# A change to a kernel

A Trainium2 kernel in raw Bass. Each change is traced through the code before it is run; then its result is given, and at the end why.

## The inputs

From the reference program:

~~~python
D_MODEL = 1024
BATCH = 1
SEQ = 256
DEPTH = 2
D_MIX = D_MODEL
CONV_CH = D_MIX // 2
SGU_CH = D_MIX - CONV_CH
CONV_GROUPS = 8
SGU_HEADS = 4
SGU_HEAD_DIM = SGU_CH // SGU_HEADS
CONV_WIDTH = 31
CHUNK = 128
D_IN = 2 * CONV_CH + 2 * SGU_CH
D_FF = 2816
N_EXPERTS = 8
TOP_K = 2
N_DENSE = (DEPTH + 1) // 2
N_MOE = DEPTH // 2
EPS = 1e-6
DEPTH_2 = 1
N_META = 16
BLOCK = 128
PAD = BLOCK - N_META
HEAD_DIM = 64
SB_HEADS = 8
SB_WIDTH = SB_HEADS * HEAD_DIM
SWA_Q_HEADS = 16
SWA_KV_HEADS = 2
SWA_GROUP = SWA_Q_HEADS // SWA_KV_HEADS
SWA_WIDTH = SWA_Q_HEADS * HEAD_DIM
SWA_KV_WIDTH = SWA_KV_HEADS * HEAD_DIM
WINDOW = 128
ROPE_THETA = 10000.0
RMS_EPS = 1e-6
SPLITS = (SB_WIDTH, SB_WIDTH, SB_WIDTH, SWA_WIDTH, SWA_KV_WIDTH, SWA_KV_WIDTH, SB_WIDTH, SWA_WIDTH, D_MODEL, D_MODEL)
IN_COLS = sum(SPLITS)
_drawn_inputs = setup_inputs
def setup_inputs(seed=0):
    out = dict(first_inputs(seed))
    for name, value in second_inputs(seed + 1).items():
        if name != "x":
            out[name + "_2"] = value
    return out
def setup_inputs(seed=0):
    import zlib
    import numpy as np
    out = dict(_drawn_inputs(seed))
    spreads = {}
    factors = {'conv_nb': 3.478,
     'sgu_nb': 3.863,
     'norm_gain_2': 7.977,
     'attn_sinks_2': 8.0,
     'final_norm_gain_2': 2.707}
    for name, (base, spread) in spreads.items():
        noise = np.random.default_rng([zlib.crc32(name.encode()), seed]).standard_normal(out[name].shape)
        drawn = base * np.exp(spread * noise) if base else spread * noise
        out[name] = __import__('jax').numpy.asarray(drawn.astype(out[name].dtype))
    for name, factor in factors.items():
        out[name] = (out[name] * factor).astype(out[name].dtype)
    return out
~~~

## The kernel

This version passes the check below. Parts that the changes do not touch are left out, as marked.

~~~python
import numpy as np
import concourse.bass as bass
from concourse import mybir
F32 = mybir.dt.float32
F32R = mybir.dt.float32r
BF16 = mybir.dt.bfloat16
I32 = mybir.dt.int32
ALU = mybir.AluOpType
ACT = mybir.ActivationFunctionType
AX = mybir.AxisListType
P = 128
T = 256
NB = T // P
D = 1024
KT = D // P
# ... lines 16 to 21 left out
FT = FF // P
NE = 8
EPS = 1e-6
ITEMS = NE + (2 * T) // (P + 1)
NEG = -1e30
RAWS, SPLITS = 4, 3
SLOT = 3072
MIX_CHUNKS = 12
FFN_CHUNKS = 24
GW = 704
TW = 352
LAYER_CHUNKS = MIX_CHUNKS + FFN_CHUNKS
MOE0 = LAYER_CHUNKS + MIX_CHUNKS
SLOTB = 2560
BCH_IN, BCH_SB, BCH_SW, BCH_OUT = 20, 2, 4, 4
Q2W = 320
META = 16
HD = 64
# ... lines 40 to 43 left out
O_SBQ, O_SBK, O_SBV, O_SWQ = 0, 512, 1024, 1536
# ... lines 45 to 50 left out
    ident = np.eye(P)
    iota = np.tile(i[None, :], (P, 1))
    small = np.concatenate([ident, iota], 1)
# ... lines 54 to 63 left out
    before = (i[:, None] < i[None, :]).astype(float)
# ... lines 65 to 73 left out
    half = HD // 2
# ... lines 75 to 85 left out
def model_program(nc, a, out):
# ... lines 87 to 102 left out
    highb = place("highb", [P, SPLITS, SLOTB], F32R, curb)
    lowb = place("lowb", [P, SPLITS, SLOTB], F32R, curb)
    spare = curb
    x = place("x", [P, NB, D], F32)
    xT_hi = place("xT_hi", [P, KT, T], F32R)
    xT_lo = place("xT_lo", [P, KT, T], F32R)
    gain = place("gain", [P, D], F32)
    small = place("small", [P, 2 * P], F32)
    ident, iota = small[:, 0:P], small[:, P:2 * P]
    eps = place("eps", [P, 1], F32)
    sumsq = place("sumsq", [P, NB], F32)
    std = place("std", [P, NB], F32)
    rstd = place("rstd", [P, NB], F32)
# ... lines 116 to 121 left out
    xn = nc.alloc_sbuf_tensor_at("xn", [P, NB, D], F32, offset=R0)
# ... lines 123 to 150 left out
    hT_hi = place("hT_hi", [P, FT, T], F32R, cur)
    hT_lo = place("hT_lo", [P, FT, T], F32R, cur)
# ... lines 153 to 167 left out
    before, ones = croute[:, 0:P], croute[:, P:2 * P]
# ... lines 169 to 183 left out
    which = place("which", [P, 3, NE], F32, cur)
# ... lines 185 to 235 left out
    ps = nc.alloc_psum_tensor("ps", [P, 8, 512], F32)
    TP = (4, 5)
    DOWN = (6, 7, 0, 1)
    def f(t):
        return t.bitcast(F32)
    def sem(name):
        return nc.alloc_semaphore(name)
    w_landed = [sem(f"w_landed{s}") for s in range(RAWS)]
# ... lines 244 to 255 stand in the diff
    pad_made, ct_filled, ct_made = sem("pad_made"), sem("ct_filled"), sem("ct_made")
    conv_step = sem("conv_step")
# ... lines 258 to 269 left out
    logits_ready, logit_made, expo_made = sem("logits_ready"), sem("logit_made"), sem("expo_made")
# ... lines 271 to 278 left out
    PE_TILE = 2
# ... lines 280 to 329 left out
    def make_high_item(act, i, j):
# ... lines 331 to 333 left out
        nc.scalar.activation(high[:, j % SPLITS, 0:n], raw[:, j % RAWS, 0:n], ACT.Copy).then_inc(hi_made, 1)
    def make_low(dve, c):
        dve.wait_ge(hi_made, c + 1)
        n = words(c)
        nc.vector.tensor_tensor(low[:, c % SPLITS, 0:n], raw[:, c % RAWS, 0:n], f(high[:, c % SPLITS, 0:n]),
                                ALU.subtract).then_inc(lo_made, 1)
    def make_low_item(dve, i, j):
        dve.wait_ge(hi_made, chunk(i, j + 1))
        n = words(chunk(0, j))
        nc.vector.tensor_tensor(low[:, j % SPLITS, 0:n], raw[:, j % RAWS, 0:n], f(high[:, j % SPLITS, 0:n]),
                                ALU.subtract).then_inc(lo_made, 1)
    def three(out, xh, xl, wh, wl, first, last):
# ... lines 346 to 360 stand in the diff
    GATHER_AFTER = {19: (0, 1), 21: (2, 3)}
# ... lines 362 to 381 left out
    merged_made, x2_made, out_written = sem("merged_made"), sem("x2_made"), sem("out_written")
# ... lines 383 to 390 left out
    SBO, SWO = O_SBQ, O_SWQ
    def gates_of(q):
        out = []
        for kind, start, width, to in (("z", O_SBZ, SBW, SBO), ("z", O_SWZ, SWW, SWO), ("g", O_GSB, 2 * D, 0)):
# ... lines 395 to 402 left out
    def second_loads(sp, n_items):
        sp.wait_ge(lo_made, chunk(n_items, 0))
        for c in range(BCH_IN + BCH_SB + BCH_SW + BCH_OUT):
            if c >= RAWS:
                sp.wait_ge(blo_made, c - RAWS + 1)
            if c < BCH_IN:
                src = a["w_in_2"][0, :, c * Q2W:c * Q2W + Q2W].rearrange("(t p) n -> p t n", p=P)
            else:
# ... lines 411 to 413 left out
                src = w[0, 2 * n * P:(2 * n + 2) * P, :].rearrange("(t p) n -> p t n", p=P)
            sp.dma_start(slot_view(rawb, c % RAWS, src.shape[1], src.shape[2]), src).then_inc(wb_landed[c % RAWS], 16)
        for b in range(NB):
            sp.wait_ge(xn_made, 2 * NORMS - 1 + b)
            sp.dma_start(out[0, b * P:b * P + P, :], xn[:, b, :]).then_inc(out_written, 16)
        sp.wait_ge(out_written, 32)
    def second_small_loads(pool):
        pool.wait_ge(xn_made, 10)
        pool.dma_start(xm[:, :], a["meta_tokens_2"]).then_inc(xm_landed, 16)
        pool.dma_start(csec[:, :], a["c_second"]).then_inc(second_landed, 16)
        pool.dma_start(sinks[:, :], a["attn_sinks_2"][0:1, :].to_broadcast([P, SWH])).then_inc(second_landed, 16)
# ... lines 425 to 427 left out
        pool.wait_ge(second_landed, 32)
# ... lines 429 to 435 stand in the diff
            ins.then_inc(act_steps, 1)
            act.wait_ge(act_steps, steps[0])
        made = [0]
        def high_upto(c):
            while made[0] <= min(c, 29):
                c1 = made[0]
                act.wait_ge(wb_landed[c1 % RAWS], 16 * (c1 // RAWS + 1))
                if c1 >= SPLITS:
                    act.wait_ge(bw_used, c1 - SPLITS + 1)
                n = words_b(c1)
# ... lines 446 to 460 stand in the diff
                             ACT.Copy).then_inc(mt_hi_made, 1)
        for q in range(9):
            high_upto(q + 2)
            act.wait_ge(bw_used, q + 1)
# ... lines 465 to 513 left out
        for w in range(4):
# ... lines 515 to 517 left out
            for n in range(8):
                ins = nc.scalar.activation(prob[:, n, :], ps[:, sw_place(n)[0], sw_place(n)[1]:sw_place(n)[1] + T], ACT.Exp,
                                           bias=nmax[:, n:n + 1], accum_out=den[:, n:n + 1])
# ... lines 521 to 530 left out
        for q in range(9, BCH_IN):
            high_upto(q + 2)
            act.wait_ge(bw_used, q + 1)
            for kind, lo, hi, to in gates_of(q):
                for b in range(NB):
                    src = ps[:, 2 * (q % 2) + b, lo:hi]
# ... lines 537 to 548 left out
            if q == 12:
                for m in range(2):
# ... lines 551 to 565 stand in the diff
                c1 = made[0]
                dve.wait_ge(bhi_made, c1 + 1)
                n = words_b(c1)
                nc.vector.tensor_tensor(lowb[:, c1 % SPLITS, 0:n], rawb[:, c1 % RAWS, 0:n], f(highb[:, c1 % SPLITS, 0:n]),
# ... lines 570 to 584 stand in the diff
        for q in range(9):
            low_upto(q + 2)
            if q in META_TILES:
                lo, hi, to = META_TILES[q]
                k = META_ORDER.index(q)
                dve.wait_ge(bw_used, q + 1)
# ... lines 591 to 593 left out
        half = HD // 2
# ... lines 595 to 651 left out
        def gate_output(q):
            for kind, lo, hi, to in gates_of(q):
# ... lines 654 to 661 left out
                nc.vector.tensor_tensor(qkv[:, :, to:to + hi - lo], qkv[:, :, to:to + hi - lo], sbz[:, :, off:off + hi - lo],
                                        ALU.mult).then_inc(zmul_made, 1)
        gate_output(8)
        for q in range(9, BCH_IN):
            low_upto(q + 2)
            gate_output(q)
            if q == 12:
                for m in range(2):
# ... lines 670 to 676 stand in the diff
                c = slice(half_ * 512, half_ * 512 + 512)
                dve.wait_ge(bw_used, BCH_IN + BCH_SB)
                dve.wait_ge(gs_made, gs_total)
                nc.vector.tensor_tensor(merged[:, b, c], ps[:, DOWN[2 * b + half_], :], gsig[:, b, c], ALU.mult).then_inc(merged_made, 1)
        low_upto(25)
        low_upto(27)
        for b in range(NB):
            for half_ in range(2):
                c = slice(half_ * 512, half_ * 512 + 512)
                g2 = gsig[:, b, D + half_ * 512:D + half_ * 512 + 512]
# ... lines 687 to 704 stand in the diff
        mm.then_inc(mt_filled, 1)
        pe.wait_ge(mt_lo_made, 1)
        def input_tile(q):
# ... lines 708 to 710 left out
            wh, wl = (slot_view(r, q % SPLITS, KT, Q2W) for r in (highb, lowb))
# ... lines 712 to 724 left out
        def read_of(q):
# ... lines 726 to 730 left out
            last = gates_of(q)[-1][0]
            count = 2 * sum(k == last for k, _ in pieces)
# ... lines 733 to 736 left out
        for n in range(10):
# ... lines 738 to 746 left out
            else:
                for t in range(2):
                    for b in range(NB):
                        if n < 4:
                            first = (O_SBQ if n < 2 else O_SBK) + (2 * (n % 2) + t) * P
                            src = qkv[:, b, first:first + P]
# ... lines 753 to 870 left out
        for q in range(9, BCH_IN):
            input_tile(q)
            if q == 12:
                pe.wait_ge(zmul_made, 1 + sum(k == "z" for t in range(9, 11) for k, *_ in gates_of(t)))
                for m in range(2):
                    for t in range(2):
                        for b in range(NB):
                            first = SBO + (2 * m + t) * P
                            mm = nc.tensor.transpose(ps[:, TP[m], (2 * t + b) * P:(2 * t + b + 1) * P], qkv[:, b, first:first + P], ident)
                    mm.then_inc(ot_filled, 1)
        pe.wait_ge(zmul_made, sum(k == "z" for t in range(8, BCH_IN) for k, *_ in gates_of(t)))
        pe.wait_ge(ot_lo, 2)
        big_transposes(lambda b, k: qkv[:, b, SWO + k * P:SWO + k * P + P])
# ... lines 884 to 890 stand in the diff
        pe.wait_ge(*read_of(18))
        for n in range(BCH_SB):
            branch(BCH_IN + n, (2 * n, 2 * n + 1), sbT_hi, sbT_lo, down_bank, n == 0, n == BCH_SB - 1)
        for n in range(BCH_SW):
            branch(BCH_IN + BCH_SB + n, (2 * n, 2 * n + 1), xT_hi, xT_lo, merge_bank, n == 0, n == BCH_SW - 1)
        pe.wait_ge(merged_made, 8)
        big_transposes(lambda b, k: merged[:, b, k * P:k * P + P])
        pe.wait_ge(xt_lo, 28)
# ... lines 899 to 909 stand in the diff
    def dense_transposes(pe, j):
        for m in DENSE_AFTER.get(j, ()):
# ... lines 912 to 914 left out
            for kk in range(2):
                t = (2 * m + kk) % (4 * TW // P)
                for b in range(NB):
                    mm = nc.tensor.transpose(ps[:, TP[m % 2], (2 * kk + b) * P:(2 * kk + b + 1) * P],
                                             h[:, b, t * P:t * P + P], ident)
            mm.then_inc(ht_filled, 1)
# ... lines 921 to 926 stand in the diff
                    load(sp, c, mixer_source(l, j))
# ... lines 928 to 938 left out
            sp.wait_ge(routed, 1)
            n_items = sp.value_load(plan[0:1, 3:4], min_val=NE - 1, max_val=ITEMS - 1) + 1
            with sp.Fori(NE, ITEMS) as i:
                with sp.If(i < n_items):
                    e = sp.value_load(plan[0:1, bass.ds(i - NE, 1)], min_val=0, max_val=NE - 1)
                    for j in range(FFN_CHUNKS):
                        load_item(sp, i, j, expert_source(e, j))
# ... lines 946 to 957 stand in the diff
                pool.dma_start(rows[0:4, :], a["sgu_b"][l]).then_inc(mix_landed, 16)
                for n, name in enumerate(("conv_b", "conv_ng", "conv_nb")):
# ... lines 960 to 962 left out
                pool.dma_start(sgu_g[:, :], a["sgu_ng"][l:l + 1, :].to_broadcast([P, CC])).then_inc(mix_landed, 16)
                pool.dma_start(sgu_o[:, :], a["sgu_nb"][l:l + 1, :].to_broadcast([P, CC])).then_inc(mix_landed, 16)
# ... lines 965 to 972 left out
            def sgu_gain(l):
                for b in range(NB):
                    pool.wait_ge(vnorm_made, NB * SH * l + SH * (b + 1))
# ... lines 976 to 983 stand in the diff
            load_gain(1, a["norm_ffn"][0:1, :])
            load_gain(2, a["norm_mix"][1:2, :])
            pool.wait_ge(x_made, 8)
# ... lines 987 to 991 left out
            pool.wait_ge(x_made, 12)
# ... lines 993 to 1000 left out
        def _(act):
            made = [0]
            def high_upto(c):
# ... lines 1004 to 1018 stand in the diff
                for b in range(NB):
                    act.wait_ge(w_used, c0 + 2)
                    nc.scalar.activation(sig[:, b, :], ps[:, b, :], ACT.Sigmoid).then_inc(sig_made, 1)
                high_upto(c0 + 6)
                for m in range(2):
                    act.wait_ge(ct_filled, 2 * l + m + 1)
                    nc.scalar.activation(cT[:, 2 * m:2 * m + 2, TAPS - 1:], ps[:, TP[m], :].rearrange("p (t n) -> p t n", t=2),
                                         ACT.Copy).then_inc(ct_made, 1)
                high_upto(c0 + 7)
                for b in range(NB):
                    act.wait_ge(w_used, c0 + 6)
# ... lines 1030 to 1033 left out
                for n in range(NB * SH):
                    act.wait_ge(vnorm_ready, l + 1)
                    b, hh = n // SH, n % SH
                    part = v[:, b, hh * P:hh * P + P]
# ... lines 1038 to 1044 left out
                nc.scalar.activation(yT[:, PE_TILE, :], ps[:, 6, 0:T], ACT.Identity,
                                     bias=cols[:, 4 + PE_TILE:5 + PE_TILE]).then_inc(y2_made, 1)
# ... lines 1047 to 1051 left out
                for m in range(2):
                    act.wait_ge(yc_filled, 2 * l + m + 1)
                    nc.scalar.activation(sq[:, 2 * m:2 * m + 2, :], ps[:, TP[m], :].rearrange("p (t n) -> p t n", t=2),
                                         ACT.Square).then_inc(sq_made, 1)
                act.wait_ge(var_filled, l + 1)
                nc.scalar.activation(std8[:, :], ps[0:8, 2, 0:T], ACT.Sqrt, bias=eps[0:8, 0:1]).then_inc(std8_made, 1)
                for m in range(2):
                    act.wait_ge(yn_made, 2 * l + m + 1)
                    for t in (2 * m, 2 * m + 1):
                        ins = nc.scalar.activation(sq[:, t, :], yT[:, t, :], ACT.Silu, scale=cols[:, 8 + t:9 + t],
                                                   bias=cols[:, 12 + t:13 + t])
# ... lines 1063 to 1080 stand in the diff
                    if q >= 4:
                        act.wait_ge(ht_filled, dense_free(q))
                    nc.scalar.activation(h[:, b, (q % 4) * TW:(q % 4) * TW + TW], ps[:, b, :][:, 0:TW], ACT.Silu).then_inc(silu_made, 1)
            def dense_hidden_high(m):
                act.wait_ge(ht_filled, m + 1)
                nc.scalar.activation(hT_hi[:, 2 * m:2 * m + 2, :], ps[:, TP[m % 2], :].rearrange("p (t n) -> p t n", t=2),
                                     ACT.Copy).then_inc(ht_hi, 1)
            for j in range(FFN_CHUNKS):
                high_upto(c0 + min(j + 2, FFN_CHUNKS + 1))
                if j < 16 and j % 2 == 0:
# ... lines 1091 to 1104 stand in the diff
            nc.scalar.activation(share[:, :, :], share[:, :, :], ACT.Exp).then_inc(expo_made, 1)
            def gathered_high(fill, p):
                act.wait_ge(tp_filled, fill + 1)
                nc.scalar.activation(xe_hi[:, p * 2 * P:(p + 1) * 2 * P], ps[:, TP[p % 2], 0:2 * P], ACT.Copy).then_inc(tp_hi, 1)
            def item(i, mh, finish):
                first = isinstance(i, int)
# ... lines 1111 to 1149 left out
            n_items = act.value_load(plan[0:1, 3:4], min_val=NE - 1, max_val=ITEMS - 1) + 1
            with act.Fori(NE, ITEMS) as i:
# ... lines 1152 to 1158 stand in the diff
            steps = [0]
            def low_upto(c):
                while made[0] <= c:
                    make_low(dve, made[0])
                    made[0] += 1
            def step(ins):
# ... lines 1165 to 1191 stand in the diff
                dve.wait_ge(prep_filled, 2 * l + 2)
                nc.vector.tensor_copy(cols[:, :], ps[:, 6, 0:16 + CT * TAPS]).then_inc(prep_made, 1)
                nc.vector.tensor_tensor(wsT[:, :, :], ps[:, 7, :].rearrange("p (h t) -> p h t", h=SH),
                                        causal.rearrange("p (o t) -> p o t", o=1).to_broadcast([P, SH, P]),
                                        ALU.mult).then_inc(prep_made, 1)
                low_upto(c0 + 5)
                for b in range(NB):
                    dve.wait_ge(w_used, c0 + 4)
                    dve.wait_ge(sig_made, 2 * l + b + 1)
                    nc.vector.tensor_tensor(c_tok[:, b, :], sig[:, b, :], ps[:, 2 + b, :], ALU.mult).then_inc(c_made, 1)
# ... lines 1202 to 1206 left out
                def conv(first_tap, last_tap):
                    for k in range(first_tap, last_tap):
                        for n, t in enumerate(DVE_TILES, base + len(DVE_TILES) * k):
                            w = cols[:, 16 + TAPS * t + k:17 + TAPS * t + k]
                            src = cT[:, t, k:k + T]
# ... lines 1212 to 1236 left out
                for b in range(NB):
                    dve.wait_ge(sp_filled, 2 * l + b + 1)
                    dve.wait_ge(u_made, 2 * l + b + 1)
                    for hh in range(SH):
                        part = u[:, b, hh * P:hh * P + P]
# ... lines 1242 to 1257 left out
                nc.vector.reciprocal(rstd8[:, :], std8[:, :]).then_inc(rstd8_made, 1)
                for m in range(2):
                    dve.wait_ge(rb_filled, 2 * l + m + 1)
                    dve.wait_ge(yc_made, 2 * l + m + 1)
                    nc.vector.tensor_tensor(yT[:, 2 * m:2 * m + 2, :], yT[:, 2 * m:2 * m + 2, :],
                                            ps[:, 3 - m, :].rearrange("p (t n) -> p t n", t=2), ALU.mult).then_inc(yn_made, 1)
                for m in range(2):
                    dve.wait_ge(cat_hi, 4 * l + 3 + m)
# ... lines 1266 to 1281 stand in the diff
                if j < 16 and j % 2 == 1:
                    q = j // 2
                    for b in range(NB):
                        dve.wait_ge(w_used, MIX_CHUNKS + 2 * q + 2)
                        dve.wait_ge(silu_made, 2 * q + b + 1)
                        part = h[:, b, (q % 4) * TW:(q % 4) * TW + TW]
                        nc.vector.tensor_tensor(part, part, ps[:, 2 + b, 0:TW], ALU.mult).then_inc(mult_made, 1)
                for m in DENSE_AFTER.get(j, ()):
# ... lines 1290 to 1303 stand in the diff
            dve.wait_ge(logits_ready, 1)
            step(nc.vector.tensor_copy(logit[:, :, :], ps[:, 0, 0:NB * NE].rearrange("p (b e) -> p b e", b=NB)))
            step(nc.vector.tensor_reduce(top[:, :], logit[:, :, :], AX.X, ALU.max))
            nc.vector.tensor_tensor(share[:, :, :], logit[:, :, :],
                                    top[:, :].rearrange("p (b o) -> p b o", o=1).to_broadcast([P, NB, NE]),
                                    ALU.subtract).then_inc(logit_made, 1)
# ... lines 1310 to 1368 left out
            def item(i, ml):
# ... lines 1370 to 1376 left out
                for j in range(3, FFN_CHUNKS + 2):
# ... lines 1378 to 1380 left out
                    if c < 16 and c % 4 == 3:
                        g = c // 4
                        dve.wait_ge(w_used, chunk(i, c) + 1)
                        for t in range(2):
                            dve.wait_ge(esilu_made, 8 * i + 2 * g + t + 1)
                            part = eh[:, g * GW + t * TW:g * GW + t * TW + TW]
# ... lines 1387 to 1423 left out
            n_items = dve.value_load(plan[0:1, 3:4], min_val=NE - 1, max_val=ITEMS - 1) + 1
            with dve.Fori(NE, ITEMS) as i:
                with dve.If(i < n_items):
                    item(i, low_item)
# ... lines 1428 to 1446 stand in the diff
                        for b in range(NB):
                            t = 2 * m + kk
                            mm = nc.tensor.transpose(ps[:, banks[m], (2 * kk + b) * P:(2 * kk + b + 1) * P],
                                                     src[:, b, t * P:t * P + P], ident)
                    mm.then_inc(count, 1)
            def mixer(l):
                c0 = LAYER_CHUNKS * l
# ... lines 1454 to 1470 stand in the diff
                        nc.tensor.transpose(ps[:, 6, 0:16], rows16[:, :], ident[0:16, 0:16])
                        for t in range(CT):
                            mm = nc.tensor.transpose(ps[:, 6, 16 + TAPS * t:16 + TAPS * (t + 1)], conv_rows[:, t * P:t * P + P],
                                                     ident[0:TAPS, 0:TAPS])
# ... lines 1475 to 1500 left out
                def out_chunk(n):
# ... lines 1502 to 1509 stand in the diff
                out_chunk(1)
                pe.wait_ge(conv_step, len(DVE_TILES) * TAPS * (l + 1))
                for m in range(2):
                    for kk in range(2):
# ... lines 1514 to 1526 left out
                out_chunk(2)
# ... lines 1528 to 1548 stand in the diff
                c = c0 + 16 + d
                pe.wait_ge(lo_made, c + 1)
                tiles = down_tiles(d)
# ... lines 1552 to 1570 stand in the diff
            nc.tensor.matmul(ps[:, 1, NE:2 * NE], ones, chosen[:, 0, :], start=False, stop=True)
# ... lines 1572 to 1591 left out
            def item(i):
                first = isinstance(i, int)
                for j in range(16):
# ... lines 1595 to 1600 left out
                    wh, wl = (slot_view(r, j % SPLITS, 4, GW) for r in (high, low))
# ... lines 1602 to 1671 left out
~~~

## The check

Each version is built for the chip and then run in the instruction-level simulator with its race detector on. The run must end, and the outputs must be finite and agree with the reference within bounds. A version can fail by a data race, a semaphore race, a deadlock, NaN or inf, wrong values, a read of memory that it has not written, or a refusal by the build. The simulator fills memory that was never written with NaN and refuses most reads of bytes that still belong to an earlier tile. The race detector takes semaphore waits and drains, with what follows from them, as order. Queue order serves between TensorE's matmuls and transposes, except in the row-tile case below; on another engine it does not order a compute instruction's write after an earlier compute instruction's read, whatever the distance. It also counts as data races, when nothing orders them, two engines on one PSUM bank and 32-partition quadrant, reads included; two matmuls from different row tiles of one tiling mode into one bank and quadrant; and two Pool instructions in which different Q7 cores both read or both write the same 16 partitions, the cores being counted from each operand's start partition. A wait on an engine's compute instruction covers its earlier compute instructions. Most reads of SBUF or PSUM bytes last written under another tensor's name are refused, padding included.

## Change 1, to the kernel above

~~~diff
--- before.py
+++ after.py
@@ -244,12 +244,14 @@
     hi_made, lo_made, w_used = sem("hi_made"), sem("lo_made"), sem("w_used")
     wb_landed = [sem(f"wb_landed{s}") for s in range(RAWS)]
     bhi_made, blo_made, bw_used = sem("bhi_made"), sem("blo_made"), sem("bw_used")
-    x_landed, small_landed, gain_landed = sem("x_landed"), sem("small_landed"), sem("gain_landed")
+    x_landed = [sem(f"x_landed{b}") for b in range(NB)]
+    gain_landed = [sem("gain0_landed"), sem("gain_landed")]
+    small_landed = sem("small_landed")
     mix_landed, route_landed, second_landed = sem("mix_landed"), sem("route_landed"), sem("second_landed")
     eps_made = sem("eps_made")
     sumsq_made, std_made, rstd_made, xn_made = sem("sumsq_made"), sem("std_made"), sem("rstd_made"), sem("xn_made")
     xt_filled, xt_hi, xt_lo = sem("xt_filled"), sem("xt_hi"), sem("xt_lo")
-    x_made = sem("x_made")
+    acc_ready, x_made = sem("acc_ready"), sem("x_made")
     dve_steps, act_steps = sem("dve_steps"), sem("act_steps")
     sig_made, c_made = sem("sig_made"), sem("c_made")
     prep_filled, prep_made = sem("prep_filled"), sem("prep_made")
@@ -346,15 +348,25 @@
         nc.tensor.matmul(out, xh, wh, start=first, stop=False)
         nc.tensor.matmul(out, xh, wl, start=False, stop=False)
         return nc.tensor.matmul(out, xl, wh, start=False, stop=last)
-    def row_product(hT, lT, tiles, s, acc_of, blocks, first, last, rings=None):
+    def row_product(hT, lT, tiles, s, acc_of, blocks, first, last, rings=None, done=None):
         hr, lr = rings or (high, low)
         wh, wl = (slot_view(r, s, len(tiles), D) for r in (hr, lr))
+        def products(n, t, b):
+            for half in range(2):
+                c = slice(half * 512, half * 512 + 512)
+                mm = three(ps[:, acc_of(b, half), :], hT[:, t, b * P:b * P + P], lT[:, t, b * P:b * P + P],
+                           wh[:, n, c], wl[:, n, c], first and n == 0, last and n == len(tiles) - 1)
+            return mm
+        if done is not None:
+            for b in range(blocks):
+                for n, t in enumerate(tiles):
+                    mm = products(n, t, b)
+                if b < blocks - 1:
+                    mm.then_inc(done, 1)
+            return mm
         for n, t in enumerate(tiles):
             for b in range(blocks):
-                for half in range(2):
-                    c = slice(half * 512, half * 512 + 512)
-                    mm = three(ps[:, acc_of(b, half), :], hT[:, t, b * P:b * P + P], lT[:, t, b * P:b * P + P],
-                               wh[:, n, c], wl[:, n, c], first and n == 0, last and n == len(tiles) - 1)
+                mm = products(n, t, b)
         return mm
     BATCHES = ((0, 4), (4, 8), (8, 11), (11, 15), (15, 19), (19, 22))
     BATCH_GROUPS = (1, 2, 2, 3, 4, 4)
@@ -429,7 +441,7 @@
         pool.tensor_copy(sbm[:, :], csec[:, 2 * P:3 * P]).then_inc(masks_made, 1)
         pool.tensor_copy(swm[:, :, :], csec[:, 3 * P:7 * P].rearrange("p (b n) -> p b n", b=NB)).then_inc(masks_made, 1)
         pool.tensor_copy(identb[:, :], ident).then_inc(masks_made, 1)
-    def second_scalar(act, n_items, norm_stats, norm_high):
+    def second_scalar(act, n_items, norm_std, xt_high):
         steps = [0]
         def step(ins):
             steps[0] += 1
@@ -446,15 +458,18 @@
                 nc.scalar.activation(highb[:, c1 % SPLITS, 0:n], rawb[:, c1 % RAWS, 0:n], ACT.Copy).then_inc(bhi_made, 1)
                 made[0] += 1
         act.wait_ge(tp_freed, fill_no(n_items, 4))
-        norm_stats(4)
-        act.wait_ge(xn_made, 10)
-        norm_stats(5)
+        norm_std(4, 0)
+        norm_std(4, 1)
+        act.wait_ge(xn_made, 9)
+        norm_std(5, 0)
+        norm_std(5, 1)
         act.wait_ge(xm_landed, 16)
         nc.scalar.activation(xm_junk[:, :], xm[:, :], ACT.Square, accum_out=meta_s[:, 0:1]).then_inc(meta_sum, 1)
         act.wait_ge(meta_sum, 1)
         nc.scalar.activation(meta_s[:, 1:2], meta_s[:, 0:1], ACT.Sqrt, bias=eps[0:META, 0:1], scale=1.0 / D).then_inc(meta_std, 1)
         high_upto(0)
-        norm_high(4)
+        xt_high(4, 0)
+        xt_high(4, 1)
         act.wait_ge(mt_filled, 1)
         act.wait_ge(mt_zero, 3)
         nc.scalar.activation(mT_hi[:, :, 0:META], ps[:, 2, 0:KT * META].rearrange("p (t n) -> p t n", t=KT),
@@ -551,15 +566,18 @@
                     act.wait_ge(ot_filled, m + 1)
                     nc.scalar.activation(sbT_hi[:, 2 * m:2 * m + 2, :], ps[:, TP[m], :].rearrange("p (t n) -> p t n", t=2),
                                          ACT.Copy).then_inc(ot_hi, 1)
-        norm_high(5)
+        xt_high(5, 0)
+        xt_high(5, 1)
         high_upto(23)
         high_upto(25)
         high_upto(27)
-        norm_high(6)
+        xt_high(6, 0)
+        xt_high(6, 1)
         high_upto(29)
-        act.wait_ge(x2_made, 4)
-        norm_stats(6)
-    def second_vector(dve, n_items, step, norm_apply, norm_low):
+        act.wait_ge(x2_made, 2)
+        norm_std(6, 0)
+        norm_std(6, 1)
+    def second_vector(dve, n_items, step, norm_sum, norm_apply, xt_low):
         made = [0]
         def low_upto(c):
             while made[0] <= min(c, 29):
@@ -570,15 +588,20 @@
                                         ALU.subtract).then_inc(blo_made, 1)
                 made[0] += 1
         dve.wait_ge(tp_freed, fill_no(n_items, 4))
-        norm_apply(4, x)
+        norm_sum(4)
+        norm_apply(4, x, 0)
+        norm_apply(4, x, 1)
         step(nc.vector.memset(one[:, :], 1.0))
         dve.wait_ge(xn_made, 10)
-        norm_apply(5, xn)
+        norm_sum(5)
+        norm_apply(5, xn, 0)
+        norm_apply(5, xn, 1)
         dve.wait_ge(meta_std, 1)
         step(nc.vector.reciprocal(meta_s[:, 2:3], meta_s[:, 1:2]))
         nc.vector.scalar_tensor_tensor(xm[:, :], xm[:, :], meta_s[:, 2:3], gain[0:META, :], ALU.mult, ALU.mult).then_inc(meta_made, 1)
         low_upto(0)
-        norm_low(4)
+        xt_low(4, 0)
+        xt_low(4, 1)
         dve.wait_ge(mt_hi_made, 1)
         nc.vector.tensor_tensor(mT_lo[:, :, 0:META], ps[:, 2, 0:KT * META].rearrange("p (t n) -> p t n", t=KT),
                                 f(mT_hi[:, :, 0:META]), ALU.subtract).then_inc(mt_lo_made, 1)
@@ -670,7 +693,8 @@
                     dve.wait_ge(ot_hi, m + 1)
                     nc.vector.tensor_tensor(sbT_lo[:, 2 * m:2 * m + 2, :], ps[:, TP[m], :].rearrange("p (t n) -> p t n", t=2),
                                             f(sbT_hi[:, 2 * m:2 * m + 2, :]), ALU.subtract).then_inc(ot_lo, 1)
-        norm_low(5)
+        xt_low(5, 0)
+        xt_low(5, 1)
         low_upto(23)
         for b in range(NB):
             for half_ in range(2):
@@ -687,18 +711,28 @@
                 dve.wait_ge(bw_used, BCH_IN + BCH_SB + BCH_SW)
                 step(nc.vector.tensor_tensor(g2, ps[:, merge_bank(b, half_), :], g2, ALU.mult))
                 nc.vector.tensor_tensor(merged[:, b, c], merged[:, b, c], g2, ALU.add).then_inc(merged_made, 1)
-        norm_low(6)
+        xt_low(6, 0)
+        xt_low(6, 1)
         low_upto(29)
-        for b in range(NB):
+        def add_last(b):
             for half_ in range(2):
                 part = x[:, b, half_ * 512:half_ * 512 + 512]
-                dve.wait_ge(bw_used, 30)
+                if b == 0:
+                    dve.wait_ge(acc_ready, 4)
+                else:
+                    dve.wait_ge(bw_used, BCH_IN + BCH_SB + BCH_SW + BCH_OUT)
                 nc.vector.tensor_tensor(part, part, ps[:, DOWN[2 * b + half_], :], ALU.add).then_inc(x2_made, 1)
+        add_last(0)
+        norm_apply(6, xn, 0)
+        add_last(1)
         dve.wait_ge(x2_made, 4)
-        norm_apply(6, xn)
+        norm_sum(6)
+        norm_apply(6, xn, 1)
     gs_total = 2 * sum(kind == "g" for q in range(9, BCH_IN) for kind, *_ in gates_of(q))
     def second_tensor(pe, n_items, norm_transposes):
-        norm_transposes(5, 4)
+        norm_transposes(5, 4, 0)
+        norm_transposes(5, 4, 1)
+        pe.wait_ge(xt_lo, 20)
         pe.wait_ge(meta_made, 1)
         for k in range(KT):
             mm = nc.tensor.transpose(ps[:, 2, k * META:k * META + META], xm[:, k * P:k * P + P], ident[0:META, 0:META])
@@ -884,7 +918,9 @@
         pe.wait_ge(xt_lo, 24)
         def branch(c, tiles, hT, lT, acc, first, last):
             pe.wait_ge(blo_made, c + 1)
-            row_product(hT, lT, tiles, c % SPLITS, acc, NB, first, last, (highb, lowb)).then_inc(bw_used, 1)
+            out_last = c == BCH_IN + BCH_SB + BCH_SW + BCH_OUT - 1
+            mm = row_product(hT, lT, tiles, c % SPLITS, acc, NB, first, last, (highb, lowb), acc_ready if out_last else None)
+            mm.then_inc(bw_used, 1)
         def down_bank(b, half):
             return DOWN[2 * b + half]
         pe.wait_ge(*read_of(19))
@@ -899,11 +935,11 @@
         for n in range(BCH_OUT):
             branch(26 + n, (2 * n, 2 * n + 1), xT_hi, xT_lo, down_bank, n == 0, n == BCH_OUT - 1)
     def big_transposes(src):
-        for m in range(4):
-            for kk in range(2):
-                for b in range(NB):
-                    mm = nc.tensor.transpose(ps[:, 4 + m, (2 * kk + b) * P:(2 * kk + b + 1) * P], src(b, 2 * m + kk), ident)
-            mm.then_inc(xt_filled, 1)
+        for b in range(NB):
+            for m in range(2):
+                for kk in range(4):
+                    mm = nc.tensor.transpose(ps[:, 4 + 2 * b + m, kk * P:kk * P + P], src(b, 4 * m + kk), ident)
+                mm.then_inc(xt_filled, 1)
     DENSE_AFTER = {2: (0,), 4: (1,), 6: (2, 3), 8: (4,), 10: (5,), 12: (6, 7), 14: (8,), 16: (9, 10)}
     def dense_free(q):
         return -(-(-(-TW * (q - 3) // P)) // 2)
@@ -921,6 +957,10 @@
     with nc.Block() as block:
         @block.sync
         def _(sp):
+            for b in range(NB):
+                sp.dma_start(x[:, b, :], a["x"][0, b * P:b * P + P, :]).then_inc(x_landed[b], 16)
+            sp.dma_start(gain[:, :], a["norm_mix"][0:1, :].to_broadcast([P, D])).then_inc(gain_landed[0], 16)
+            sp.dma_start(small[:, :], a["c_small"]).then_inc(small_landed, 16)
             c = 0
             for l in range(2):
                 for j in range(MIX_CHUNKS):
@@ -946,12 +986,9 @@
             second_loads(sp, n_items)
         @block.gpsimd
         def _(pool):
-            pool.dma_start(x[:, :, :], a["x"][0].rearrange("(b p) d -> p b d", p=P)).then_inc(x_landed, 16)
-            pool.dma_start(small[:, :], a["c_small"]).then_inc(small_landed, 16)
             def load_gain(n, src):
-                if n:
-                    pool.wait_ge(xn_made, 2 * n)
-                pool.dma_start(gain[:, :], src.to_broadcast([P, D])).then_inc(gain_landed, 16)
+                pool.wait_ge(xn_made, 2 * n)
+                pool.dma_start(gain[:, :], src.to_broadcast([P, D])).then_inc(gain_landed[1], 16)
             def load_mix(l):
                 rows = rows16[:, :]
                 pool.dma_start(cmix[:, :], a["c_mix"]).then_inc(mix_landed, 16)
@@ -976,8 +1013,8 @@
                     pool.tensor_tensor(v[:, b, :], v[:, b, :], sgu_g[:, :], ALU.mult).then_inc(vg_made, 1)
                     pool.wait_ge(vg_made, NB * l + b + 1)
                     pool.tensor_tensor(v[:, b, :], v[:, b, :], sgu_o[:, :], ALU.add).then_inc(vn_made, 1)
-            load_gain(0, a["norm_mix"][0:1, :])
             load_mix(0)
+            pool.wait_ge(small_landed, 16)
             pool.wait_ge(mix_landed, 16 * 9)
             diagonals(0)
             sgu_gain(0)
@@ -1004,15 +1041,21 @@
                 while made[0] <= c:
                     make_high(act, made[0])
                     made[0] += 1
-            def norm_stats(n):
-                nc.scalar.activation(xn[:, 0, :], x[:, 0, :], ACT.Square, accum_out=sumsq[:, 0:1]).then_inc(sumsq_made, 1)
-                act.wait_ge(sumsq_made, 2 * n + 2)
-                nc.scalar.activation(std[:, :], sumsq[:, :], ACT.Sqrt, bias=eps[:, 0:1], scale=1.0 / D).then_inc(std_made, 1)
-            def norm_high(tn):
-                for m in range(4):
-                    act.wait_ge(xt_filled, 4 * tn + m + 1)
-                    nc.scalar.activation(xT_hi[:, 2 * m:2 * m + 2, :], ps[:, 4 + m, :].rearrange("p (t n) -> p t n", t=2),
-                                         ACT.Copy).then_inc(xt_hi, 1)
+            def norm_std(n, b):
+                if b == 0:
+                    nc.scalar.activation(xn[:, 0, :], x[:, 0, :], ACT.Square, accum_out=sumsq[:, 0:1]).then_inc(sumsq_made, 1)
+                act.wait_ge(sumsq_made, 2 * n + b + 1)
+                nc.scalar.activation(std[:, b:b + 1], sumsq[:, b:b + 1], ACT.Sqrt, bias=eps[:, 0:1], scale=1.0 / D).then_inc(std_made, 1)
+            def xt_high(tn, b):
+                for m in range(2):
+                    act.wait_ge(xt_filled, 4 * tn + 2 * b + m + 1)
+                    nc.scalar.activation(xT_hi[:, 4 * m:4 * m + 4, b * P:b * P + P],
+                                         ps[:, 4 + 2 * b + m, :].rearrange("p (t n) -> p t n", t=4), ACT.Copy).then_inc(xt_hi, 1)
+            def norm(n, tn):
+                norm_std(n, 0)
+                xt_high(tn, 0)
+                norm_std(n, 1)
+                xt_high(tn, 1)
             def mixer(l):
                 c0 = LAYER_CHUNKS * l
                 high_upto(c0 + 3)
@@ -1063,18 +1106,18 @@
                         ins.then_inc(cs_made, 1)
                     act.wait_ge(cs_made, 4 * l + 2 * m + 2)
                     nc.scalar.activation(xT_hi[:, 2 * m:2 * m + 2, :], sq[:, 2 * m:2 * m + 2, :], ACT.Copy).then_inc(cat_hi, 1)
-            act.wait_ge(small_landed, 16)
             act.wait_ge(eps_made, 1)
-            act.wait_ge(x_landed, 16)
-            norm_stats(0)
+            act.wait_ge(x_landed[0], 16)
+            norm_std(0, 0)
+            norm_std(0, 1)
             high_upto(0)
-            norm_high(0)
+            xt_high(0, 0)
+            xt_high(0, 1)
             mixer(0)
             c0 = MIX_CHUNKS
             high_upto(c0 + 1)
-            act.wait_ge(x_made, 4)
-            norm_stats(1)
-            norm_high(1)
+            act.wait_ge(x_made, 2)
+            norm(1, 1)
             def dense_silu(q):
                 for b in range(NB):
                     act.wait_ge(w_used, MIX_CHUNKS + 2 * q + 1)
@@ -1091,14 +1134,12 @@
                     dense_silu(j // 2)
                 for m in DENSE_AFTER.get(j, ()):
                     dense_hidden_high(m)
-            act.wait_ge(x_made, 8)
-            norm_stats(2)
-            norm_high(2)
+            act.wait_ge(x_made, 6)
+            norm(2, 2)
             mixer(1)
             high_upto(MOE0 + 1)
-            act.wait_ge(x_made, 12)
-            norm_stats(3)
-            norm_high(3)
+            act.wait_ge(x_made, 10)
+            norm(3, 3)
             for b in range(NB):
                 nc.scalar.activation(xn_hi[:, b, :], xn[:, b, :], ACT.Copy).then_inc(xs_hi, 1)
             act.wait_ge(logit_made, 1)
@@ -1152,7 +1193,7 @@
                 with act.If(i < n_items):
                     item(i, high_item, finish)
             finish(n_items)
-            second_scalar(act, n_items, norm_stats, norm_high)
+            second_scalar(act, n_items, norm_std, xt_high)
         @block.vector
         def _(dve):
             made = [0]
@@ -1165,27 +1206,39 @@
                 steps[0] += 1
                 ins.then_inc(dve_steps, 1)
                 dve.wait_ge(dve_steps, steps[0])
-            def norm_apply(n, target):
+            def norm_sum(n):
                 nc.vector.tensor_tensor_reduce(out=xn[:, 1, :], in0=x[:, 1, :], in1=x[:, 1, :], scale=1.0, scalar=0.0,
                                                op0=ALU.mult, op1=ALU.add, accum_out=sumsq[:, 1:2]).then_inc(sumsq_made, 1)
-                dve.wait_ge(std_made, n + 1)
-                nc.vector.reciprocal(rstd[:, :], std[:, :]).then_inc(rstd_made, 1)
-                dve.wait_ge(rstd_made, n + 1)
-                dve.wait_ge(gain_landed, 16 * (n + 1))
-                for b in range(NB):
-                    nc.vector.scalar_tensor_tensor(target[:, b, :], x[:, b, :], rstd[:, b:b + 1], gain[:, :], ALU.mult,
-                                                   ALU.mult).then_inc(xn_made, 1)
-            def norm_low(tn):
-                for m in range(4):
-                    dve.wait_ge(xt_hi, 4 * tn + m + 1)
-                    nc.vector.tensor_tensor(xT_lo[:, 2 * m:2 * m + 2, :], ps[:, 4 + m, :].rearrange("p (t n) -> p t n", t=2),
-                                            f(xT_hi[:, 2 * m:2 * m + 2, :]), ALU.subtract).then_inc(xt_lo, 1)
-            def add_output(count):
-                for b in range(NB):
-                    for half in range(2):
-                        part = x[:, b, half * 512:half * 512 + 512]
-                        dve.wait_ge(w_used, count)
-                        nc.vector.tensor_tensor(part, part, ps[:, DOWN[2 * b + half], :], ALU.add).then_inc(x_made, 1)
+            def norm_apply(n, target, b):
+                dve.wait_ge(std_made, 2 * n + b + 1)
+                nc.vector.reciprocal(rstd[:, b:b + 1], std[:, b:b + 1]).then_inc(rstd_made, 1)
+                dve.wait_ge(rstd_made, 2 * n + b + 1)
+                dve.wait_ge(gain_landed[min(n, 1)], 16 * max(n, 1))
+                nc.vector.scalar_tensor_tensor(target[:, b, :], x[:, b, :], rstd[:, b:b + 1], gain[:, :], ALU.mult,
+                                               ALU.mult).then_inc(xn_made, 1)
+            def xt_low(tn, b):
+                for m in range(2):
+                    dve.wait_ge(xt_hi, 4 * tn + 2 * b + m + 1)
+                    nc.vector.tensor_tensor(xT_lo[:, 4 * m:4 * m + 4, b * P:b * P + P],
+                                            ps[:, 4 + 2 * b + m, :].rearrange("p (t n) -> p t n", t=4),
+                                            f(xT_hi[:, 4 * m:4 * m + 4, b * P:b * P + P]), ALU.subtract).then_inc(xt_lo, 1)
+            def add_output(n, b):
+                for half in range(2):
+                    part = x[:, b, half * 512:half * 512 + 512]
+                    if b == 0:
+                        dve.wait_ge(acc_ready, n + 1)
+                    else:
+                        dve.wait_ge(w_used, (MIX_CHUNKS, LAYER_CHUNKS, MOE0)[n])
+                    nc.vector.tensor_tensor(part, part, ps[:, DOWN[2 * b + half], :], ALU.add).then_inc(x_made, 1)
+            def add_and_norm(n):
+                add_output(n, 0)
+                norm_apply(n + 1, xn, 0)
+                add_output(n, 1)
+                dve.wait_ge(x_made, 4 * n + 4)
+                norm_sum(n + 1)
+                xt_low(n + 1, 0)
+                norm_apply(n + 1, xn, 1)
+                xt_low(n + 1, 1)
             def mixer(l):
                 c0 = LAYER_CHUNKS * l
                 low_upto(c0 + 4)
@@ -1266,16 +1319,17 @@
                     nc.vector.tensor_tensor(xT_lo[:, 2 * m:2 * m + 2, :], sq[:, 2 * m:2 * m + 2, :],
                                             f(xT_hi[:, 2 * m:2 * m + 2, :]), ALU.subtract).then_inc(cat_lo, 1)
                 low_upto(c0 + 13)
-                add_output(c0 + MIX_CHUNKS)
             nc.vector.memset(eps[:, :], EPS).then_inc(eps_made, 1)
-            dve.wait_ge(x_landed, 16)
-            norm_apply(0, xn)
+            dve.wait_ge(x_landed[1], 16)
+            norm_sum(0)
+            for b in range(NB):
+                dve.wait_ge(x_landed[b], 16)
+                norm_apply(0, xn, b)
             low_upto(0)
-            norm_low(0)
+            xt_low(0, 0)
+            xt_low(0, 1)
             mixer(0)
-            dve.wait_ge(x_made, 4)
-            norm_apply(1, xn)
-            norm_low(1)
+            add_and_norm(0)
             c0 = MIX_CHUNKS
             for j in range(FFN_CHUNKS):
                 low_upto(c0 + min(j + 2, FFN_CHUNKS + 1))
@@ -1290,14 +1344,9 @@
                     dve.wait_ge(ht_hi, m + 1)
                     nc.vector.tensor_tensor(hT_lo[:, 2 * m:2 * m + 2, :], ps[:, TP[m % 2], :].rearrange("p (t n) -> p t n", t=2),
                                             f(hT_hi[:, 2 * m:2 * m + 2, :]), ALU.subtract).then_inc(ht_lo, 1)
-            add_output(LAYER_CHUNKS)
-            dve.wait_ge(x_made, 8)
-            norm_apply(2, xn)
-            norm_low(2)
+            add_and_norm(1)
             mixer(1)
-            dve.wait_ge(x_made, 12)
-            norm_apply(3, xn)
-            norm_low(3)
+            add_and_norm(2)
             for b in range(NB):
                 dve.wait_ge(xs_hi, b + 1)
                 nc.vector.tensor_tensor(xn_lo[:, b, :], xn[:, b, :], f(xn_hi[:, b, :]), ALU.subtract).then_inc(xs_lo, 1)
@@ -1428,19 +1477,24 @@
             finish(n_items)
             add_scattered(fill_no(n_items, 0), 0)
             add_scattered(fill_no(n_items, 2), 1)
-            second_vector(dve, n_items, step, norm_apply, norm_low)
+            second_vector(dve, n_items, step, norm_sum, norm_apply, xt_low)
         @block.tensor
         def _(pe):
-            def norm_transposes(n, tn):
-                pe.wait_ge(xn_made, 2 * n + 2)
-                for m in range(4):
-                    for kk in range(2):
-                        for b in range(NB):
-                            k = 2 * m + kk
-                            mm = nc.tensor.transpose(ps[:, 4 + m, (2 * kk + b) * P:(2 * kk + b + 1) * P],
-                                                     xn[:, b, k * P:k * P + P], ident)
+            def norm_transposes(n, tn, b):
+                pe.wait_ge(xn_made, 2 * n + b + 1)
+                for m in range(2):
+                    for kk in range(4):
+                        k = 4 * m + kk
+                        mm = nc.tensor.transpose(ps[:, 4 + 2 * b + m, kk * P:kk * P + P], xn[:, b, k * P:k * P + P], ident)
                     mm.then_inc(xt_filled, 1)
-                pe.wait_ge(xt_lo, 4 * tn + 4)
+            def first_products(n, product):
+                for b in range(NB):
+                    norm_transposes(n, n, b)
+                    pe.wait_ge(xt_lo, 4 * n + 2 * b + 2)
+                    if b == 0 and n:
+                        pe.wait_ge(x_made, 4 * n)
+                    mm = product(b)
+                return mm
             def token_transposes(src, banks, count):
                 for m in range(2):
                     for kk in range(2):
@@ -1454,17 +1508,25 @@
                 for j in range(8):
                     c = c0 + j
                     q, kh = j // 2, j % 2
-                    pe.wait_ge(lo_made, c + 1)
+                    if j:
+                        pe.wait_ge(lo_made, c + 1)
                     if j == 4:
                         pe.wait_ge(sig_made, 2 * l + 2)
                     if j == 6:
                         pe.wait_ge(c_made, 2 * l + 2)
                     wh, wl = (slot_view(r, c % SPLITS, 4, 512) for r in (high, low))
-                    for k in range(4):
-                        for b in range(NB):
+                    def product(b):
+                        pe.wait_ge(lo_made, c + 1)
+                        for k in range(4):
                             kt = 4 * kh + k
                             mm = three(ps[:, 2 * (q % 2) + b, :], xT_hi[:, kt, b * P:b * P + P], xT_lo[:, kt, b * P:b * P + P],
                                        wh[:, k, :], wl[:, k, :], kt == 0, kt == KT - 1)
+                        return mm
+                    if j == 0:
+                        mm = first_products(2 * l, product)
+                    else:
+                        for b in range(NB):
+                            mm = product(b)
                     mm.then_inc(w_used, 1)
                     if j == 2:
                         pe.wait_ge(mix_landed, 16 * 9 * (l + 1))
@@ -1502,8 +1564,9 @@
                     c = c0 + 8 + n
                     pe.wait_ge(lo_made, c + 1)
                     k = OUT_ROWS[n]
-                    row_product(xT_hi, xT_lo, (k, k + 1), c % SPLITS, lambda b, half: DOWN[2 * b + half], NB,
-                                n == 0, n == 3).then_inc(w_used, 1)
+                    mm = row_product(xT_hi, xT_lo, (k, k + 1), c % SPLITS, lambda b, half: DOWN[2 * b + half], NB,
+                                     n == 0, n == 3, done=acc_ready if n == 3 else None)
+                    mm.then_inc(w_used, 1)
                 pe.wait_ge(cat_lo, 4 * l + 2)
                 pe.wait_ge(y2_made, l + 1)
                 out_chunk(0)
@@ -1528,21 +1591,27 @@
                 pe.wait_ge(cat_lo, 4 * l + 4)
                 out_chunk(3)
             pe.wait_ge(small_landed, 16)
-            norm_transposes(0, 0)
             mixer(0)
-            norm_transposes(1, 1)
             c0 = MIX_CHUNKS
             for j in range(16):
                 q, up = j // 2, j % 2
                 c = c0 + j
-                pe.wait_ge(lo_made, c + 1)
+                if j:
+                    pe.wait_ge(lo_made, c + 1)
                 if q:
                     pe.wait_ge(mult_made if up else silu_made, 2 * q)
                 wh, wl = (slot_view(r, c % SPLITS, KT, TW) for r in (high, low))
-                for k in range(KT):
-                    for b in range(NB):
+                def product(b):
+                    pe.wait_ge(lo_made, c + 1)
+                    for k in range(KT):
                         mm = three(ps[:, 2 * up + b, 0:TW], xT_hi[:, k, b * P:b * P + P], xT_lo[:, k, b * P:b * P + P],
                                    wh[:, k, :], wl[:, k, :], k == 0, k == KT - 1)
+                    return mm
+                if j == 0:
+                    mm = first_products(1, product)
+                else:
+                    for b in range(NB):
+                        mm = product(b)
                 mm.then_inc(w_used, 1)
                 dense_transposes(pe, j)
             for d in range(8):
@@ -1552,19 +1621,19 @@
                 pe.wait_ge(ht_lo, tiles[-1] // 2 + 1)
                 if d == 0:
                     pe.wait_ge(silu_made, 16)
-                row_product(hT_hi, hT_lo, tiles, c % SPLITS, lambda b, half: DOWN[2 * b + half], NB, d == 0,
-                            d == 7).then_inc(w_used, 1)
+                mm = row_product(hT_hi, hT_lo, tiles, c % SPLITS, lambda b, half: DOWN[2 * b + half], NB, d == 0,
+                                 d == 7, done=acc_ready if d == 7 else None)
+                mm.then_inc(w_used, 1)
                 dense_transposes(pe, 16 + d)
-            norm_transposes(2, 2)
             mixer(1)
-            norm_transposes(3, 3)
             pe.wait_ge(route_landed, 32)
-            for b in range(NB):
+            def router_product(b):
                 for k in range(KT):
                     for n, part in enumerate((xT_hi, xT_lo)):
                         mm = nc.tensor.matmul(ps[:, 0, b * NE:b * NE + NE], f(part[:, k, b * P:b * P + P]), router[:, k, :],
                                               start=(k == 0 and n == 0), stop=(k == KT - 1 and n == 1))
-            mm.then_inc(logits_ready, 1)
+                return mm
+            first_products(3, router_product).then_inc(logits_ready, 1)
             pe.wait_ge(chosen_made, 1)
             nc.tensor.matmul(ps[:, 1, 0:NE], before, chosen[:, 0, :], start=True, stop=True)
             nc.tensor.matmul(ps[:, 1, NE:2 * NE], before, chosen[:, 1, :], start=True, stop=False)
~~~

### Trace

1. The hunks in order.
- Semaphores: `x_landed` and `gain_landed` become lists, and `acc_ready` is new.
- `row_product` gains `done`: block-major order, with one increment after block 0.
- `second_scalar`: `norm_stats` splits into `norm_std(n, b)` and `norm_high` into `xt_high(tn, b)`. The `xn_made` wait goes from 10 to 9 and the `x2_made` wait from 4 to 2.
- `second_vector`: `norm_sum`, `norm_apply(n, target, b)`, `xt_low` and `add_last`.
- `second_tensor`: per-block transposes, then `xt_lo` 20. `branch` passes `acc_ready` on chunk 29.
- `big_transposes`: bank 4+2b+m.
- Sync loads `x`, the first `gain` and `small`. Pool loses these loads and waits on `small_landed`.
- Act, DVE and PE bodies go per block, with `add_and_norm` and `first_products`. Act drops its `small_landed` wait.

2. `sumsq_made` has two incrementers: Act's Square into `sumsq[:, 0:1]` and DVE's `norm_sum` into `sumsq[:, 1:2]`. The old wait `2 * n + 2` needed both. The new wait is `act.wait_ge(sumsq_made, 2 * n + b + 1)`, so b = 0 waits for 2n+1, one increment past the previous norm. Can DVE's increment be that one?

3. n = 0.
- Act waits for `eps_made` and `x_landed[0]` 16, issues the Square, waits `sumsq_made >= 1`, then issues Sqrt reading `sumsq[:, 0:1]`.
- DVE does the memset of `eps`, waits `x_landed[1]` 16, then runs `norm_sum(0)` with `.then_inc(sumsq_made, 1)`.
- DVE's wait does not depend on anything Act does. Both engines are released by two separate DMAs issued back to back.
- So value 1 can come from DVE while the Square is still running. The Sqrt then reads `sumsq[:, 0:1]` with only queue order behind the accumulator write.
- The Trainium skill, "VectorE: DVE Perf Modes", reports that a ScalarE accumulator output used as the next op's scale operand is read stale when no semaphore lies between them. The wait is therefore the needed link, and two unordered increments can meet it. This is a semaphore race at the first norm of the kernel, present in the program whatever the timing.

4. n = 1, 2, 3.
- `add_and_norm(0)` runs `norm_apply(1, xn, 0)`, which waits `std_made >= 3`. That value needs Act's Sqrt (1, 0), which follows its wait `sumsq_made >= 3`.
- `norm_sum(1)` is issued only after that, so value 3 belongs to the Square alone and value 4 to DVE.
- The same holds with 5/6 at n = 2 and 7/8 at n = 3. These middle trips are ordered by `dve.wait_ge(std_made, 2 * n + b + 1)`.

5. n = 4, 5, 6.
- At n = 4 both engines wait `tp_freed, fill_no(n_items, 4)`. DVE then runs `norm_sum(4)` before any `std_made` wait, while Act runs the Square and waits for 9. Either increment gives 9, which is the fault of step 3 again.
- At n = 5 Act starts at `xn_made` 9 and DVE at 10, with `norm_sum(5)` ahead of `norm_apply(5, xn, 0)`. Value 11 is again open to both.
- At n = 6 `norm_apply(6, xn, 0)` waits `std_made` 13 before `norm_sum(6)`, so the last trip is ordered.

6. `acc_ready`. One increment each comes from mixer 0 (`n == 3`), dense (`d == 7`), mixer 1 and chunk 29, all on PE: values 1 to 4. DVE waits n+1 = 1, 2, 3 and then 4. Block 1 waits `w_used` 12, 36, 48, which equal the old `c0 + MIX_CHUNKS` and `LAYER_CHUNKS`. It then waits `bw_used` 20+2+4+4 = 30, the old constant. Block 0 accumulates in banks 6, 7 and block 1 in banks 0, 1, so DVE's early reads meet no bank that PE is still writing. Each bank still sees `first` on its first tile and `last` on its last.

7. Is there a cycle in `norm(1, 1)`?
- DVE adds block 0 (`x_made` 2). Act runs the Square and Sqrt (`std_made` 3). DVE applies (`xn_made` 3). PE transposes block 0 (`xt_filled` 5, 6), and Act copies (`xt_hi` 5, 6).
- DVE adds block 1 after `w_used` 12, which PE gave before those transposes, then `norm_sum(1)` (4) and `xt_low(1, 0)` (`xt_lo` 6).
- PE runs product 0. Act runs Sqrt (1, 1), DVE reaches `xn_made` 4, and PE transposes block 1. Every wait is met.
- For n = 0, `product(0)` needs `lo_made` 1, and `high_upto(0)` and `low_upto(0)` come before `xt_high` and `xt_low`. The chain closes without a hang.

8. PSUM reuse in `first_products`.
- Product 0 writes bank 0 (DOWN[2]), which DVE reads in `add_output(n, 1)`. `pe.wait_ge(x_made, 4 * n)` gives 4, 8, 12 and covers those reads.
- Block 1 transposes write banks 6, 7, read by `add_output(n, 0)`. The wait `xn_made` 2n+2 is a later DVE increment and covers them.
- Act and DVE on banks 4 to 7 are separated by `xt_hi` 4tn+2b+m+1.
- The router's groups share bank 0 in disjoint columns. Group 0 is complete before group 1's `start`, which clears bits and not data.

9. New layout. Bank 4+2b+m holds tiles 4m..4m+3 of block b. The reader views it as `t=4`, shape [128, 4, 128], into `xT_hi[:, 4m:4m+4, bP:bP+P]`. `big_transposes` uses the same banks and increments four times, so `xt_lo` 24 and 28 still match. Act's write of `xT_hi` follows `xt_filled`, a PE increment behind the earlier matmuls that read it.

10. Loads.
- `gain_landed[min(n, 1)]` at 16·max(n, 1) gives 16 on semaphore 0 for n = 0. On semaphore 1 it gives 16n, one load per norm behind `xn_made` 2n.
- The later `load_gain` calls are left out.
- Pool's new `small_landed` wait precedes `diagonals(0)`, and PE keeps its own.
- Act's printed instructions do not read `small` directly. Its left-out lines cannot be checked.

11. `xn` as scratch.
- The Square of norm 5 writes `xn[:, 0, :]` after `xn_made` 9, which also covers the write of `x[:, 0, :]`.
- For norm 1 it follows `x_made` 2, behind `acc_ready` and so behind PE's earlier reads of `xn`.
- `norm_sum(1)` writes `xn[:, 1, :]` later on DVE, after the same `acc_ready` wait.
- The stores at `2 * NORMS - 1 + b` are untouched, and `xn_made` still rises block 0 then block 1.

12. Weighing. Steps 6 to 11 close. The fault is `act.wait_ge(sumsq_made, 2 * n + b + 1)` at n = 0, b = 0, which unordered increments from Act and DVE can both meet. It recurs at n = 4 and 5. If DVE lands first, the unordered read of `sumsq[:, 0:1]` could show as a data race, but the ambiguous wait comes before that read and exists on every schedule. The forecast is a semaphore race at the first norm.

Verdict before the run: it fails with a semaphore race (chance of passing: 6 in 100).

### Result

The version failed with a semaphore race.

~~~text
SemaphoreRace: DVE (I-10376) increments semaphore 123:sumsq_made from 1 to 2 and is not ordered after Activation (I-873)'s wait for it >= 1, which can be met by Activation (I-871) (incremented it to 1) and also by this update: on hardware the wait may pass after either.
~~~

## Trying a fix

Steps 2, 3 and 5 found this. I-873 is Activation's wait for `sumsq_made` >= 1, I-871 its Square and I-10376 DVE's `norm_sum(0)`. Each engine's sum needs its own count. Splitting the semaphore mends n = 0, 4 and 5 while the per-block overlap stays.

~~~diff
--- before.py
+++ after.py
@@ -250,5 +250,6 @@
     mix_landed, route_landed, second_landed = sem("mix_landed"), sem("route_landed"), sem("second_landed")
     eps_made = sem("eps_made")
-    sumsq_made, std_made, rstd_made, xn_made = sem("sumsq_made"), sem("std_made"), sem("rstd_made"), sem("xn_made")
+    sumsq_made = [sem(f"sumsq_made{b}") for b in range(NB)]
+    std_made, rstd_made, xn_made = sem("std_made"), sem("rstd_made"), sem("xn_made")
     xt_filled, xt_hi, xt_lo = sem("xt_filled"), sem("xt_hi"), sem("xt_lo")
     acc_ready, x_made = sem("acc_ready"), sem("x_made")
@@ -1044,6 +1045,6 @@
             def norm_std(n, b):
                 if b == 0:
-                    nc.scalar.activation(xn[:, 0, :], x[:, 0, :], ACT.Square, accum_out=sumsq[:, 0:1]).then_inc(sumsq_made, 1)
-                act.wait_ge(sumsq_made, 2 * n + b + 1)
+                    nc.scalar.activation(xn[:, 0, :], x[:, 0, :], ACT.Square, accum_out=sumsq[:, 0:1]).then_inc(sumsq_made[0], 1)
+                act.wait_ge(sumsq_made[b], n + 1)
                 nc.scalar.activation(std[:, b:b + 1], sumsq[:, b:b + 1], ACT.Sqrt, bias=eps[:, 0:1], scale=1.0 / D).then_inc(std_made, 1)
             def xt_high(tn, b):
@@ -1209,5 +1210,5 @@
             def norm_sum(n):
                 nc.vector.tensor_tensor_reduce(out=xn[:, 1, :], in0=x[:, 1, :], in1=x[:, 1, :], scale=1.0, scalar=0.0,
-                                               op0=ALU.mult, op1=ALU.add, accum_out=sumsq[:, 1:2]).then_inc(sumsq_made, 1)
+                                               op0=ALU.mult, op1=ALU.add, accum_out=sumsq[:, 1:2]).then_inc(sumsq_made[1], 1)
             def norm_apply(n, target, b):
                 dve.wait_ge(std_made, 2 * n + b + 1)
~~~

Each count now has one incrementing engine and rises once per norm, so `n + 1` names exactly the sum that the Sqrt reads. At norm 5, `xn_made` 9 and 10 still order the rewrites of `sumsq`, `std` and `xn`. One more semaphore is used, and a left-out use of `sumsq_made` would break, which is unlikely. The larger risk is a fault in the unseen mixer or item lines that this early race hid. A pass is the likelier outcome. Chance of passing: 82 in 100.

The patched version passed the check.

The run confirms that the split removes the reported race and that the check finds no second fault behind it; the patched version was not run on a chip. The patch cures the fault: each wait names one instruction. It gives up no overlap and no part of the change. The forecast's "a left-out use of `sumsq_made` would break, which is unlikely" was a guess at left-out lines, and the build and run met no such use.

## Why change 1 failed

The message shows the rule, for increments of 1 as here: an increment that a wait does not count must be ordered after the wait, or after the increments that the wait counted. DVE's increment at norm 0 is ordered after neither, so either engine's increment can meet the wait for 1. In the passing kernel `act.wait_ge(sumsq_made, 2 * n + 2)` needed both the Square and the reduce, so their order did not matter.

A chip would be harmed when DVE finishes first, since the Sqrt could read `sumsq[:, 0:1]` before the accumulator write lands; the stale reads that step 3 cites were measured for a scale operand.

The trace in hindsight. Step 3 decided it: DVE waits only on `x_landed[1]` before `norm_sum(0)`. Step 8 has an index slip: the banks that `first_products(n, ...)` reuses are read by `add_output(n - 1, 1)` and `add_output(n - 1, 0)`, not by `add_output(n, ...)`, and with that index the waits `x_made` 4n and `xn_made` 2n+2 do cover the reads. Step 10 says that the later `load_gain` calls are left out, but `load_gain(1, ...)` and `load_gain(2, ...)` are printed; only those after them are not.

The recurrences in step 5, at 9 and 11, are read from the code: the message reports only the first norm, and the patched version does not have them. Apart from the `sumsq_made` wait and increments that step 7 passes through, the patched version keeps the lines of steps 6 to 11, so their conclusions hold in the simulator, including the dropped `small_landed` wait on Activation. Steps 5, 10 and 11 rested partly on left-out lines: `fill_no`, the `load_gain` calls after the second, `NORMS` and the unprinted Activation code.

To carry over. When a wait on a counter is lowered or split per block, list every engine that increments that semaphore and check, on the first trip and on each differently ordered trip, that every increment the wait does not count is ordered after the wait or after the increments it counts. A wait for the full count of two unordered writers is sound. With increments of 1, a wait for part of it is sound only where the uncounted increment is so ordered, as at norms 1, 2, 3 and 6.
